# A change to a kernel

A Trainium2 kernel in raw Bass. Each change is traced through the code before it is run; then its result is given, and at the end why.

## The inputs

From the reference program:

~~~python
D_MODEL = 1024
BATCH = 1
SEQ = 256
DEPTH = 2
GRID_W = 64
MEM_LEN = 256
HEAD_DIM = 64
DA_HEADS = 4
DA_VDIM = 2 * HEAD_DIM
DA_QK = DA_HEADS * 2 * HEAD_DIM
DA_V = DA_HEADS * DA_VDIM
Q_BLOCK = 128
NA_HEADS = 8
NA_W = NA_HEADS * HEAD_DIM
NA_WIN_ROWS = 8
NA_WIN_COLS = 16
NA_QCOLS = 16
NA_KCOLS = 32
SC_W = 512
SC_K = 3
N_BRANCH = 3
BRANCH_W = 512
IN_SPLITS = (DA_QK, DA_QK, DA_V, NA_W, NA_W, NA_W, SC_W, SC_W, SC_W, N_BRANCH * D_MODEL)
IN_COLS = 7680
XA_HEADS = 4
XA_DIM = D_MODEL // XA_HEADS
D_FF = 2816
FFN_K = 3
ROPE_THETA = 10000.0
LN_EPS = 1e-5
D_MIX = D_MODEL
GLA_HEADS = 4
GLA_DK = 64
GLA_DV = 128
GLA_QK = GLA_HEADS * GLA_DK
GLA_WIDTH = GLA_HEADS * GLA_DV
GLA_LOWRANK = 16
GLA_TAU = 16.0
GLA_CHUNK = 64
SSD_HEADS = 8
SSD_HEADDIM = 64
SSD_WIDTH = SSD_HEADS * SSD_HEADDIM
SSD_GROUPS = 2
SSD_STATE = 64
SSD_BC = SSD_GROUPS * SSD_STATE
SSD_CONV = 4
SSD_CONV_DIM = SSD_WIDTH + 2 * SSD_BC
SSD_CHUNK = 128
D_FF_2 = 3584
N_EXPERTS = 8
TOP_K = 2
EPS = 1e-6
def setup_inputs(seed=0):
    out = dict(first_inputs(seed))
    for name, value in second_inputs(seed + 1).items():
        if name != "x":
            out[name + "_2"] = value
    return out
def setup_inputs(seed=0):
    import zlib
    import numpy as np
    out = dict(_drawn_inputs(seed))
    spreads = {}
    factors = {'lam_q1': 3.766,
     'lam_q2': 4.191,
     'lam_k2': 5.825,
     'subln_g': 8.0,
     'rpb': 8.0,
     'ffn_conv_b': 7.385,
     'norm1_w_2': 3.745,
     'gla_a_b_2': 5.076,
     'gla_norm_w_2': 8.0,
     'conv_b_2': 6.269,
     'ssd_norm_w_2': 26.762,
     'norm2_w_2': 3.473,
     'final_norm_w_2': 23.072,
     'd_skip_2': 30.057}
    for name, (base, spread) in spreads.items():
        noise = np.random.default_rng([zlib.crc32(name.encode()), seed]).standard_normal(out[name].shape)
        drawn = base * np.exp(spread * noise) if base else spread * noise
        out[name] = __import__('jax').numpy.asarray(drawn.astype(out[name].dtype))
    for name, factor in factors.items():
        out[name] = (out[name] * factor).astype(out[name].dtype)
    return out
~~~

## The kernel

This version passes the check below. Parts that the changes do not touch are left out, as marked.

~~~python
import math
from contextlib import ExitStack, contextmanager
import numpy as np
import concourse.bass as bass
from concourse import mybir
F32 = mybir.dt.float32
F32R = mybir.dt.float32r
ALU = mybir.AluOpType
ACT = mybir.ActivationFunctionType
AX = mybir.AxisListType
P = 128
TOK = 256
D = 1024
KD = D // P
# ... lines 15 to 17 left out
CH = 2048
CW = CH // KD
# ... lines 20 to 22 left out
ETILES = EC // P
# ... lines 24 to 33 left out
    def __init__(self, eng, own, given=()):
        self.eng, self.own, self.last = eng, own, own
        self.here, self.followed = {s.name: 1 for s in given}, set()
    def now(self, sem):
        return self.here.get(sem.name, 0)
    def bump(self, sem, by=1):
        self.followed.add(sem.name)
        self.here[sem.name] = self.here.get(sem.name, 0) + by
    def next(self, sem, by=1):
        self.bump(sem, by)
        return self.now(sem)
    def count(self, sem):
        self.last = sem if sem is not None else self.own
        self.bump(self.last)
        return self.last
# ... lines 49 to 58 left out
C_ID, C_ROT, C_COS, C_SIN, C_TRI, C_BAN, C_DIAG, C_WIN, C_HALF, C_EPS1, C_EPS2, C_ONE, C_IOTA = (
    0, 128, 256, 512, 768, 896, 1024, 1152, 1216, 1218, 1219, 1220, 1221)
C_ALL = C_IOTA + P
A_LNG, A_LNB, A_SUB, A_SCW, A_FF, A_LAM0, A_LAM1, A_LAMV = 0, 24, 48, 49, 61, 149, 150, 151
A_ALL = A_LAMV + 256
B_N1, B_N2, B_ADA, B_AB, B_GN, B_CW, B_CB, B_DTB, B_ALOG, B_DS, B_SN = 0, 8, 16, 64, 66, 67, 91, 97, 105, 113, 117
# ... lines 65 to 95 left out
def program(nc, io):
    w_in, w_branch, w_mix, xa_q, xa_kv, xa_o, ffn_in, ffn_out = (
        io[n] for n in ("w_in", "w_branch", "w_mix_out", "xa_q", "xa_kv", "xa_o", "ffn_w_in", "ffn_w_out"))
    with ExitStack() as ctx:
        def sb(name, *shape, dt=F32):
            return ctx.enter_context(nc.sbuf_tensor(name, [P, *shape], dt))
        def sem(name):
            return ctx.enter_context(nc.semaphore(name))
        def tiles(ap, k):
            return ap.rearrange("p (k t) -> p k t", k=k)
        def spread(ap, k):
            return ap.rearrange("p (o t) -> p o t", o=1).broadcast_to([P, k, ap.shape[1]])
        ring_head = sb("ring_head", 6, CH)
        xT = sb("xT", KD, TOK)
        work = sb("work", 2 * CH)
        yT = tiles(work[:, 0:CH], KD)
        merged = tiles(work[:, CH:2 * CH], KD)
        bias = work[:, 0:3072].rearrange("p (h j c) -> p h j c", h=8, j=6)
        memT = sb("memT", KD, TOK)
        kb = sb("kb", 4, TOK)
# ... lines 116 to 120 left out
        probs = sb("probs", 2, 512)
        const = sb("const", C_ALL)
        ones = sb("ones", P)
# ... lines 124 to 126 left out
        std = sb("std", TOK)
# ... lines 128 to 137 left out
        dta, route, second = (sb(n, 2, 8) for n in ("dta", "route", "second"))
        cumt = sb("cumt", 24)
# ... lines 140 to 148 left out
        with ExitStack() as loads:
            ring_tail = in_scope(loads, "ring_tail", SLOTS - 6, CH)
            with ExitStack() as mixer:
                qa, ka, qb, gb, gc, hc = (in_scope(mixer, n, 4, TOK) for n in ("qa", "ka", "qb", "gb", "gc", "hc"))
                va, vb = (in_scope(mixer, n, 2, 512) for n in ("va", "vb"))
                qhalf = [[in_scope(mixer, f"qhalf{a}{m}", 4, TOK) for m in range(2)] for a in range(2)]
# ... lines 155 to 164 left out
        ident = const[:, C_ID:C_ID + P]
        rot = const[:, C_ROT:C_ROT + P]
        tri = const[:, C_TRI:C_TRI + P]
        half = [const[:, C_HALF + m:C_HALF + m + 1] for m in range(2)]
        eps1, eps2, one = (const[:, c:c + 1] for c in (C_EPS1, C_EPS2, C_ONE))
        banks = ctx.enter_context(nc.psum_tensor("bank", [P, 8, 512], F32))
        bank = [banks[:, b, :] for b in range(8)]
        alr = scores[:, 1, 0:TOK]
        half_kv = probsT[:, :, :, :, :].rearrange("p a b c t -> p (a b c t)")
        qe = [tiles(half_kv[:, 512 * m:512 * m + 512], 2) for m in range(2)]
# ... lines 175 to 182 stand in the diff
        seg = flat[:, CH:2 * CH].rearrange("p (c h t) -> p c h t", c=2, h=8)
        xw = kb[:, 0:2, :].rearrange("p k t -> p (k t)")
        dtraw, dtabs, dt, aexp, wtail = (small[:, c:c + n] for c, n in ((0, 16), (16, 16), (32, 16), (48, 8), (56, 8)))
        logit, best, placef, pair = small[:, 0:16], small[:, 16:32], small[:, 32:48], small[:, 48:56]
        htok = work[:, CH:2 * CH].rearrange("p (t d) -> p t d", t=2)
        ye = memT[:, 4:8, :].rearrange("p k t -> p (k t)")
        select, weigh = (tiles(kb[:, i, :], 2) for i in range(2))
# ... lines 190 to 195 left out
        bank_full = [sem(f"bank_full{b}") for b in range(8)]
        bank_free = [sem(f"bank_free{b}") for b in range(8)]
        tensor_step, vector_step, scalar_step, pool_step = (sem(n + "_step") for n in ("tensor", "vector", "scalar", "pool"))
        inputs_in, mem_in, par_in, bias_in, par2_in = (sem(n) for n in ("inputs_in", "mem_in", "par_in", "bias_in", "par2_in"))
        windows_out = sem("windows_out")
        x_ready, y_ready, mean_ready, centred = sem("x_ready"), sem("y_ready"), sem("mean_ready"), sem("centred")
        x_pieces, y_pieces = sem("x_pieces"), sem("y_pieces")
# ... lines 203 to 207 left out
        heads_ready, merged_ready, lam_dot, lam_exp = sem("heads_ready"), sem("merged_ready"), sem("lam_dot"), sem("lam_exp")
# ... lines 209 to 219 left out
            "part_hi", "part_done", "gate_silu", "turn_ready", "turned", "eact_hi_ready", "eact_ready"))
        gather_full, gather_hi, gather_free = sem("gather_full"), sem("gather_hi"), sem("gather_free")
# ... lines 222 to 234 stand in the diff
            return (7 + 2 * c) % SLOTS
        def fills(u):
            return range(4 * (u // 3) + u % 3, 4 * (u // 3) + u % 3 + 1 + u % 3 // 2)
        def gate_rows(k):
            n, br = (k - 12) // 3, (0, 2, 1)[(k - 12) % 3]
# ... lines 240 to 246 stand in the diff
                with f.trip(per):
                    up(1, 2 * i + 1)
# ... lines 249 to 400 left out
        def _(pe):
            f = Follow(pe, tensor_step, free)
            turn, spent = [0], []
            def mm(out, lhsT, rhs, start, stop, done=None, **kw):
                ins = nc.tensor.matmul(out, lhsT, rhs, start=start, stop=stop, **kw)
                if done is not None:
                    ins.then_inc(f.count(done), 1)
                elif spent:
                    ins.then_inc(f.count(w_used[spent.pop()]), 1)
            def chunk(k=KD, n=CW, slot=None, pieces=1):
                s = turn[0] % SLOTS if slot is None else slot
                turn[0] += 1
                pe.wait_ge(w_loaded[s], f.next(w_loaded[s], 16 * pieces))
                return tiles(ring(s)[:, 0:k * n], k), s
            def open_bank(b):
                pe.wait_ge(bank_free[b], f.now(bank_free[b]))
                f.bump(bank_free[b])
            def piece(t, pieces, ready):
                if t == 6:
                    pe.wait_ge(ready, f.next(ready))
                elif t % 2 == 0:
                    pe.wait_ge(pieces, f.next(pieces))
            def by_features(b, x, w, k, done, normed=False):
# ... lines 424 to 430 stand in the diff
                w, s = chunk(k)
                open_bank(b)
                by_features(b, x, w, k, bank_full[b], normed)
                spent.append(s)
            def tokens(b, x):
                w, s = chunk()
                open_bank(b)
                for j in range(2):
                    for t in range(KD):
                        mm(bank[b][:, j * CW:(j + 1) * CW], x[:, t, j * P:(j + 1) * P], w[:, t, :],
                           t == 0, t == KD - 1, bank_full[b] if (j, t) == (1, KD - 1) else None)
                spent.append(s)
# ... lines 443 to 452 left out
            def taken(b):
                pe.wait_ge(bank_free[b], f.now(bank_free[b]))
# ... lines 455 to 533 left out
            for l in range(DEPTH):
                with f.trip(LAYER1):
# ... lines 536 to 650 left out
                    f.bump(x_ready)
                    ffn(FF1 // CW, FFN1_TRIP)
# ... lines 653 to 656 left out
            f.bump(x_ready)
            f.bump(x_pieces, 3)
# ... lines 659 to 684 stand in the diff
                    for j in range(4):
                        ins = nc.tensor.transpose(bank[2 + t][:, j * P:(j + 1) * P], qb[:, j, t * P:(t + 1) * P], ident)
                    ins.then_inc(f.count(bank_full[2 + t]), 1)
# ... lines 688 to 711 stand in the diff
                        h = 2 * j + m
                        for a in range(2):
                            at = m * TOK + a * P
                            mm(bank[j][:, at:at + P], va[:, a, h * P:(h + 1) * P], att[:, a, h, :], True, False,
                               skip_group_check=True)
                            for n in range(max(1, 2 * a), 2 * a + 2):
# ... lines 718 to 767 stand in the diff
                var_piece(3)
                spread_rstd()
                if l == 0:
                    ffn(FF2 // CW, FFN2_TRIP)
                else:
                    w, s = chunk(KD, 8)
                    open_bank(0)
# ... lines 775 to 781 left out
                    for q in range(4):
                        open_bank(4 + q)
                        for i in range(4):
                            ins = nc.tensor.transpose(bank[4 + q][:, i * P:(i + 1) * P],
# ... lines 786 to 885 left out
        def _(dve):
# ... lines 887 to 889 left out
            def pairs(b):
                return tiles(bank[b][:, :], 2)
            def take(b, dst, src=None):
                dve.wait_ge(bank_full[b], f.next(bank_full[b]))
                v.tensor_copy(dst, pairs(b) if src is None else src).then_inc(f.count(bank_free[b]), 1)
# ... lines 895 to 1095 left out
            def rms_gain(l, which, done=None):
                v.scalar_tensor_tensor(gain[:, :], mods[:, l, 24 * which + 8:24 * which + 16], 1.0,
                                       par2[l][:, 8 * which:8 * which + 8], ALU.add, ALU.mult).then_inc(f.count(done), 1)
            def add_gated(l, which, n, b, done):
                for i in range(2):
                    k = 2 * n + i
                    v.scalar_tensor_tensor(xT[:, k, :], pairs(b)[:, i, :], mods[:, l, 24 * which + 16 + k:24 * which + 17 + k],
                                           xT[:, k, :], ALU.mult, ALU.add).then_inc(f.count(done if i else vector_step), 1)
            dve.wait_ge(par2_in, f.next(par2_in, 80))
            for l in range(DEPTH):
                v.tensor_tensor(mods[:, l, :], mods[:, l, :], par2[l][:, B_ADA:B_ADA + 48], ALU.add).then_inc(f.count(vector_step), 1)
            for l in range(DEPTH):
                p2 = par2[l]
# ... lines 1109 to 1121 stand in the diff
                for tap in (3, 2, 1, 0):
                    s = 3 - tap
                    for j in range(6):
                        w = p2[:, B_CW + 6 * tap + j:B_CW + 6 * tap + j + 1]
                        if s == 0:
                            ins = v.tensor_scalar(dst[j], raw[j], w, p2[:, B_CB + j:B_CB + j + 1], ALU.mult, ALU.add)
                        else:
# ... lines 1129 to 1138 stand in the diff
                v.scalar_tensor_tensor(dt, dtraw, 0.0, dtabs, ALU.max, ALU.add).then_inc(f.count(vector_step), 1)
                dve.wait_ge(f.last, f.now(f.last))
                v.scalar_tensor_tensor(dta[:, :, :], tiles(dt, 2), -1.0, spread(aexp, 2), ALU.mult, ALU.mult).then_inc(f.count(dta_ready), 1)
                dve.wait_ge(decay_ln, f.next(decay_ln))
                v.scalar_tensor_tensor(z, z, 0.0, tiles(scores[:, 0, :], 2), ALU.min, ALU.subtract).then_inc(f.count(vector_step), 1)
# ... lines 1144 to 1146 left out
                run = probs[:, 0, :].rearrange("p (n c) -> p n c", c=64)
                zc = z.rearrange("p j (n c) -> p (j n) c", c=64)
                for n in range(8):
                    ins = v.tensor_tensor_scan(run[:, n, :], one.to_broadcast([P, 64]), zc[:, n, :], 0.0, ALU.mult, ALU.add)
                ins.then_inc(f.count(vector_step), 1)
# ... lines 1152 to 1157 stand in the diff
                v.scalar_tensor_tensor(qs, qa[:, 0:2, :], 0.125, grow2, ALU.mult, ALU.mult).then_inc(f.count(vector_step), 1)
                v.tensor_tensor(ke, qa[:, 2:4, :], shrink, ALU.mult).then_inc(f.count(vector_step), 1)
                dve.wait_ge(f.last, f.now(f.last))
                for m in range(2):
# ... lines 1162 to 1210 stand in the diff
                dve.wait_ge(bank_full[1], f.next(bank_full[1]))
                for c in range(2):
# ... lines 1213 to 1246 stand in the diff
                    if l == 0 and n in (1, 2):
                        split_low(n - 1, n - 1)
                rms_gain(l, 1)
                normed(xT, gain, mods[:, l, 24:32] if l == 0 else None)
                if l == 0:
                    dense(lambda p, i: f.bump(gate_full[p]), FF2 // CW, FFN2_TRIP)
                else:
                    take(0, tiles(logit, 2), tiles(bank[0][:, 0:16], 2))
# ... lines 1255 to 1261 left out
                    v.tensor_tensor(pair[:, 0:2], b2[:, :, 1], b2[:, :, 0], ALU.subtract).then_inc(f.count(route_in), 1)
# ... lines 1263 to 1369 left out
        def _(eng):
            f = Follow(eng, scalar_step, free)
            a = nc.scalar
            def take(b, dst, src=None):
                eng.wait_ge(bank_full[b], f.next(bank_full[b]))
                a.copy(dst, tiles(bank[b][:, :], 2) if src is None else src).then_inc(f.count(bank_free[b]), 1)
# ... lines 1376 to 1436 left out
            for _ in range(DEPTH):
                with f.trip(LAYER1):
# ... lines 1439 to 1483 left out
                    for k in range(KD):
                        ins = a.activation(xT[:, k, :], yT[:, k, :], ACT.Identity, bias=par[:, A_LNB + 8 + k:A_LNB + 9 + k])
                    ins.then_inc(f.count(x_ready), 1)
                    def silu_conv(p):
                        eng.wait_ge(conv_ready[p], f.next(conv_ready[p]))
                        a.activation(silu[:, p, :, :], conva[:, p, :, :], ACT.Silu).then_inc(f.count(silu_ready[p]), 1)
# ... lines 1490 to 1492 left out
            def silu_gate(p):
                a.activation(silu[:, p, :, :], tiles(bank[2 * p][:, :], 2), ACT.Silu).then_inc(f.count(silu_ready[p]), 1)
            f.bump(x_ready, -1)
            for l in range(DEPTH):
                if l == 0:
                    norm(eps2, xT, x_ready, False)
                else:
                    norm(eps2, xT, added, True, (0, 2))
                biased(yT, mods[:, l, 0:8], y_pieces, y_ready)
                eng.wait_ge(conv_in, f.next(conv_in))
# ... lines 1503 to 1537 stand in the diff
                if l == 0:
                    biased(x_hi, mods[:, l, 24:32], x_hi_ready, x_hi_ready)
                    dense(silu_gate, FF2 // CW, FFN2_TRIP)
                else:
                    biased(yT, mods[:, l, 24:32], y_pieces, y_ready)
                    eng.wait_ge(route_in, f.next(route_in))
                    a.activation(pair[:, 0:2], pair[:, 0:2], ACT.Exp).then_inc(f.count(pair_exp), 1)
                    for q in range(4):
                        take(4 + q, htok[:, q // 2, 512 * (q % 2):512 * (q % 2) + 512], bank[4 + q][:, :])
                    def high(c, done):
                        kind, step, i = PARTS[c]
                        n = 2 * EC if kind != "down" else D * (min(2 * i + 2, ETILES) - 2 * i)
                        if done > 0:
                            eng.wait_ge(part_done, done)
# ... lines 1552 to 1647 left out
        for at, value in ((B_N1, columns(np.asarray(i["norm1_w_2"])[l])), (B_N2, columns(np.asarray(i["norm2_w_2"])[l])),
                          (B_ADA, columns(np.asarray(i["ada_b_2"])[l])), (B_AB, columns(np.asarray(i["gla_a_b_2"])[l])),
                          (B_GN, columns(np.asarray(i["gla_norm_w_2"])[l])), (B_CW, columns(np.asarray(i["conv_w_2"])[l])),
                          (B_CB, columns(np.asarray(i["conv_b_2"])[l])), (B_DTB, rows(np.asarray(i["dt_bias_2"])[l])),
                          (B_ALOG, rows(np.asarray(i["a_log_2"])[l])),
                          (B_DS, columns(np.repeat(np.asarray(i["d_skip_2"])[l], 64))),
# ... lines 1654 to 1660 left out
def kernel(**inputs):
# ... lines 1662 to 1665 left out
    io = {n: nc.dram_tensor(f"in_{n}", a.shape, F32, kind="ExternalInput").ap() for n, a in arrays.items()}
    io["out"] = nc.dram_tensor("outT", (D, TOK), F32, kind="ExternalOutput").ap()
    io["windows"] = nc.dram_tensor("windows", (DEPTH, 64, 8, 7, 127), F32, kind="Internal").ap()
# ... lines 1669 to 1671 left out
~~~

## The check

Each version is built for the chip and then run in the instruction-level simulator with its race detector on. The run must end, and the outputs must be finite and agree with the reference within bounds. A version can fail by a data race, a semaphore race, a deadlock, NaN or inf, wrong values, a read of memory that it has not written, or a refusal by the build. The simulator fills memory that was never written with NaN and refuses most reads of bytes that still belong to an earlier tile.

## Change 1, to the kernel above

~~~diff
--- before.py
+++ after.py
@@ -175,8 +175,9 @@
         ke, ktail = (tiles(half_kv[:, c:c + 512], 2) for c in (1024, 1536))
         ktok = [hc[:, 2 * m:2 * m + 2, :] for m in range(2)]
         att = flat[:, 4096:5120].rearrange("p (a h t) -> p a h t", a=2, h=4)
-        states = work[:, 0:768].rearrange("p (n j v) -> p n j v", n=3, j=2)
-        cmg, btok, state = tiles(work[:, 768:1280], 2), work[:, 1280:1408], work[:, 1408:1920]
+        spare = [[qhalf[a][m][:, :, :].rearrange("p k t -> p (k t)") for m in range(2)] for a in range(2)]
+        states = spare[0][0][:, 0:768].rearrange("p (n j v) -> p n j v", n=3, j=2)
+        cmg, btok, state = tiles(spare[0][1][:, 0:512], 2), spare[0][1][:, 512:640], spare[1][0][:, 0:512]
         osq = memT[:, 4:8, :]
         cme = memT[:, 0:4, :].rearrange("p k t -> p (k t)").rearrange("p (h t) -> p h t", h=8)
         cumr, ecum = flat[:, 0:CH], flat[:, 5120:6144]
@@ -222,13 +223,14 @@
         ffn_summed, out_done = sem("ffn_summed"), sem("out_done")
         alr_ready, decay_in, decay_exp, decay_ln, cum_ready, cum_exp, gla_in = (sem(n) for n in (
             "alr_ready", "decay_in", "decay_exp", "decay_ln", "cum_ready", "cum_exp", "gla_in"))
-        normed_sq, normed_std = sem("normed_sq"), sem("normed_std")
+        normed_sq, normed_sum, normed_std, normed_inv, dt_in, gates_in = (sem(n) for n in (
+            "normed_sq", "normed_sum", "normed_std", "normed_inv", "dt_in", "gates_in"))
         conv_in, conv_silu, dt_ln, dta_ready, seg_ready, seg_exp, ssd_in, state_in = (sem(n) for n in (
             "conv_in", "conv_silu", "dt_ln", "dta_ready", "seg_ready", "seg_exp", "ssd_in", "state_in"))
         back_full, back_free, result_full, result_free, part_taken = (sem(n) for n in (
             "back_full", "back_free", "result_full", "result_free", "part_taken"))
-        proj_ready, pair_exp, pair_ready, route_in, chosen_ready, crowd_ready, select_ready, final_step = (sem(n) for n in (
-            "proj_ready", "pair_exp", "pair_ready", "route_in", "chosen_ready", "crowd_ready", "select_ready", "final_step"))
+        pair_exp, pair_ready, route_in, chosen_ready, crowd_ready, select_ready, final_step = (sem(n) for n in (
+            "pair_exp", "pair_ready", "route_in", "chosen_ready", "crowd_ready", "select_ready", "final_step"))
         free = w_used + bank_free + [result_free, down_done]
         block = ctx.enter_context(nc.Block())
         def ada_slot(c):
@@ -240,7 +242,7 @@
             return 8 * br + 2 * n
         def kpn(w):
             return w.rearrange("(k p) n -> p k n", p=P)
-        cuts = [[(1536, 16), (2832, 8)]] + [[(c, CW)] for c in (0, 256, 2064, 2320, 2576, 512, 768, 1024, 1280, 1552, 1808)]
+        cuts = [[(c, CW)] for c in (2064, 2320, 2576)] + [[(1536, 16), (2832, 8)]] + [[(c, CW)] for c in (0, 256, 512, 768, 1552, 1808, 1024, 1280)]
         def ffn_steps(up, down, n, engine, per, f):
             up(0, 0)
             for i in range((n - 1) // 2):
@@ -424,7 +426,7 @@
                 for j in range(2):
                     for t in range(k):
                         if normed and j == 0:
-                            piece(t, x_pieces, x_ready)
+                            piece(t, *((y_pieces, y_ready) if x is yT else (x_pieces, x_ready)))
                         mm(bank[b][:, j * TOK:(j + 1) * TOK], w[:, t, j * P:(j + 1) * P], x[:, t, :],
                            t == 0, t == k - 1, done if (j, t) == (1, k - 1) else None)
             def features(b, x, k=KD, normed=False):
@@ -659,26 +661,37 @@
             for l in range(DEPTH):
                 turn[0] = 0
                 norm_var((0, 2) if l else (4, 6))
+                for b in range(3):
+                    features(b, yT, normed=b == 0)
                 w, s = chunk(KD, 24, pieces=2)
                 open_bank(3)
                 for t in range(KD):
-                    piece(t, y_pieces, y_ready)
                     mm(bank[3][0:16, 0:TOK], w[:, t, 0:16], yT[:, t, :], t == 0, t == KD - 1)
                 for j in range(2):
                     for t in range(KD):
                         mm(bank[3][:, TOK + 8 * j:TOK + 8 * j + 8], yT[:, t, j * P:(j + 1) * P], w[:, t, 16:24],
                            t == 0, t == KD - 1, bank_full[3] if (j, t) == (1, KD - 1) else None)
                 spent.append(s)
-                for b in (0, 1, 2, 3, 0):
+                for b in range(2):
                     features(b, yT)
-                open_bank(1)
+                taken(3)
+                open_bank(2)
                 for j in range(2):
-                    mm(bank[1][:, j * TOK:(j + 1) * TOK], kb[0:16, 2 + l, j * P:(j + 1) * P], alr[0:16, :], True, True,
-                       bank_full[1] if j else None)
-                for b in (2, 3):
-                    tokens(b, yT)
-                for b in range(4):
-                    features(b, yT)
+                    mm(bank[2][:, j * TOK:(j + 1) * TOK], kb[0:16, 2 + l, j * P:(j + 1) * P], alr[0:16, :], True, True,
+                       bank_full[2] if j else None)
+                tokens(6, yT)
+                pe.wait_ge(dta_ready, f.next(dta_ready))
+                open_bank(5)
+                for c in range(2):
+                    mm(bank[5][:, 8 * c:8 * c + 8], tri, dta[:, c, :], True, True)
+                mm(bank[5][:, 16:24], ones[:, :], dta[:, 0, :], True, True, bank_full[5])
+                for q in range(4):
+                    open_bank(q)
+                    for i in range(4):
+                        c, h = q // 2, 4 * (q % 2) + i
+                        mm(bank[q][:, i * P:(i + 1) * P], dta[:, c, h:h + 1].to_broadcast([P, P]), tri, True, True,
+                           bank_full[q] if i == 3 else None)
+                tokens(7, yT)
                 pe.wait_ge(conv_silu, f.next(conv_silu))
                 for t in range(2):
                     open_bank(2 + t)
@@ -688,24 +701,36 @@
                 open_bank(1)
                 nc.tensor.transpose(bank[1][:, 0:P], ka[:, 0, 0:P], ident).then_inc(f.count(bank_full[1]), 1)
                 pe.wait_ge(gla_in, f.next(gla_in))
-                open_bank(1)
+                open_bank(0)
                 for t in range(2):
                     for j in range(2):
-                        ins = nc.tensor.transpose(bank[1][:, (2 * t + j) * P:(2 * t + j + 1) * P], ktail[:, j, t * P:(t + 1) * P], ident)
-                ins.then_inc(f.count(bank_full[1]), 1)
+                        ins = nc.tensor.transpose(bank[0][:, (2 * t + j) * P:(2 * t + j + 1) * P], ktail[:, j, t * P:(t + 1) * P], ident)
+                ins.then_inc(f.count(bank_full[0]), 1)
                 for a in range(2):
                     open_bank(2 + a)
                     for h in range(4):
                         mm(bank[2 + a][:, h * P:(h + 1) * P], ke[:, h // 2, a * P:(a + 1) * P],
                            qe[h % 2][:, h // 2, a * P:(a + 1) * P], True, True, bank_full[2 + a] if h == 3 else None)
-                taken(1)
+                pe.wait_ge(ssd_in, f.next(ssd_in))
+                open_bank(1)
+                for c in range(2):
+                    for g in range(2):
+                        mm(bank[1][:, (2 * c + g) * P:(2 * c + g + 1) * P], ka[:, 0, c * P:(c + 1) * P], cmg[:, g, c * P:(c + 1) * P],
+                           True, True, bank_full[1] if (c, g) == (1, 1) else None)
+                features(6, yT)
+                taken(0)
                 for j in range(2):
-                    open_bank(j)
+                    open_bank(4 + j)
                     for n in range(3):
                         for m in range(2):
                             h = 2 * j + m
-                            mm(bank[j][64 * m:64 * m + 64, n * P:(n + 1) * P], ktok[n % 2][:, n // 2, h * 64:h * 64 + 64],
-                               va[:, n // 2, h * P:(h + 1) * P], True, True, bank_full[j] if (n, m) == (2, 1) else None)
+                            mm(bank[4 + j][64 * m:64 * m + 64, n * P:(n + 1) * P], ktok[n % 2][:, n // 2, h * 64:h * 64 + 64],
+                               va[:, n // 2, h * P:(h + 1) * P], True, True, bank_full[4 + j] if (n, m) == (2, 1) else None)
+                pe.wait_ge(state_in, f.next(state_in))
+                open_bank(2)
+                mm(bank[2][:, :], btok, xw, True, True, bank_full[2])
+                features(7, yT)
+                taken(5)
                 for j in range(2):
                     open_bank(j)
                     for m in range(2):
@@ -718,50 +743,60 @@
                                 at = m * TOK + n * 64
                                 mm(bank[j][:, at:at + 64], states[:, n - 1, j, :], qe[m][:, j, n * 64:n * 64 + 64],
                                    False, n == 2 * a + 1, bank_full[j] if (m, n) == (1, 3) else None, skip_group_check=True)
-                pe.wait_ge(normed_sq, f.next(normed_sq))
-                for j in range(2):
-                    open_bank(4 + j)
-                    for m in range(2):
-                        mm(bank[4 + j][:, m * TOK:(m + 1) * TOK], ones[:, :], osq[:, 2 * j + m, :], True, True,
-                           bank_full[4 + j] if m else None)
-                pe.wait_ge(dta_ready, f.next(dta_ready))
-                for q in range(4):
-                    open_bank(q)
-                    for i in range(4):
-                        c, h = q // 2, 4 * (q % 2) + i
-                        mm(bank[q][:, i * P:(i + 1) * P], dta[:, c, h:h + 1].to_broadcast([P, P]), tri, True, True,
-                           bank_full[q] if i == 3 else None)
-                open_bank(0)
-                for c in range(2):
-                    mm(bank[0][:, 8 * c:8 * c + 8], tri, dta[:, c, :], True, True)
-                mm(bank[0][:, 16:24], ones[:, :], dta[:, 0, :], True, True, bank_full[0])
-                pe.wait_ge(ssd_in, f.next(ssd_in))
-                open_bank(1)
-                for c in range(2):
-                    for g in range(2):
-                        mm(bank[1][:, (2 * c + g) * P:(2 * c + g + 1) * P], ka[:, 0, c * P:(c + 1) * P], cmg[:, g, c * P:(c + 1) * P],
-                           True, True, bank_full[1] if (c, g) == (1, 1) else None)
-                pe.wait_ge(state_in, f.next(state_in))
-                open_bank(2)
-                mm(bank[2][:, :], btok, xw, True, True, bank_full[2])
                 pe.wait_ge(pair_ready, f.next(pair_ready))
                 for j in range(2):
-                    open_bank(j)
+                    open_bank(2 + j)
                     for i in range(2):
                         for m in range(2):
                             h = 4 * j + 2 * i + m
                             for c in range(2):
-                                out = bank[j][64 * m:64 * m + 64, i * TOK + c * P:i * TOK + (c + 1) * P]
+                                out = bank[2 + j][64 * m:64 * m + 64, i * TOK + c * P:i * TOK + (c + 1) * P]
                                 mm(out, vb[:, c, h * 64:h * 64 + 64], seg[:, c, h, :], True, c == 0, skip_group_check=True)
                             mm(out, state[:, h * 64:h * 64 + 64], cme[:, h, :], False, True,
-                               bank_full[j] if (i, m) == (1, 1) else None, skip_group_check=True)
+                               bank_full[2 + j] if (i, m) == (1, 1) else None, skip_group_check=True)
+                features(6, yT)
                 pe.wait_ge(normed_sq, f.next(normed_sq))
-                open_bank(4)
-                for j in range(4):
-                    mm(bank[4][:, 0:TOK], ones[:, :], hc[:, j, :], j == 0, j == 3, bank_full[4] if j == 3 else None)
+                for h in range(4):
+                    for t in range(2):
+                        mm(bank[4][:, 2 * h + t:2 * h + t + 1], osq[:, h, t * P:(t + 1) * P], ones[:, 0:1], True, True,
+                           normed_sum if (h, t) == (3, 1) else None)
+                pe.wait_ge(normed_sq, f.next(normed_sq))
+                for t in range(2):
+                    for j in range(4):
+                        mm(bank[5][:, t:t + 1], hc[:, j, t * P:(t + 1) * P], ones[:, 0:1], j == 0, j == 3,
+                           normed_sum if (j, t) == (3, 1) else None)
+                pe.wait_ge(normed_inv, f.next(normed_inv))
+                for j in range(2):
+                    open_bank(4 + j)
+                    for i in range(4):
+                        mm(bank[4 + j][:, i * P:(i + 1) * P], std[:, 16 + 4 * j + i:17 + 4 * j + i].to_broadcast([P, P]), ident, True, True,
+                           bank_full[4 + j] if i == 3 else None)
+                pe.wait_ge(normed_inv, f.next(normed_inv))
+                open_bank(3)
+                for t in range(2):
+                    mm(bank[3][:, t * P:(t + 1) * P], std[:, 24 + t:25 + t].to_broadcast([P, P]), ident, True, True,
+                       bank_full[3] if t else None)
+                features(7, yT)
+                def half_out(n, w, tops, begin, done=None):
+                    for t in tops:
+                        for j in range(2):
+                            last = done is not None and (t, j) == (tops[-1], 1)
+                            mm(bank[n][:, j * TOK:(j + 1) * TOK], w[:, t, j * P:(j + 1) * P], merged[:, t, :],
+                               begin and (t, j) == (tops[0], 0), done is not None and t == tops[-1], done if last else None,
+                               skip_group_check=True)
+                pe.wait_ge(merged_ready, f.next(merged_ready))
+                outs = []
+                for n in range(2):
+                    outs.append(chunk())
+                    open_bank(n)
+                    half_out(n, outs[n][0], range(4, 8), True)
                 pe.wait_ge(merged_ready, f.next(merged_ready))
                 for n in range(4):
-                    features(n, merged)
+                    if n < 2:
+                        half_out(n, outs[n][0], range(4), False, bank_full[n])
+                        spent.append(outs[n][1])
+                    else:
+                        features(n, merged)
                     f.bump(bank_free[n], -1)
                     if n:
                         var_piece(n - 1)
@@ -1109,13 +1144,8 @@
                 dve.wait_ge(f.last, f.now(f.last))
                 rms_gain(l, 0)
                 normed(xT, gain)
-                dve.wait_ge(bank_full[3], f.next(bank_full[3]))
-                v.tensor_tensor(tiles(dtraw, 2), tiles(bank[3][:, TOK:TOK + 16], 2), spread(p2[:, B_DTB:B_DTB + 8], 2), ALU.add).then_inc(f.count(vector_step), 1)
-                dve.wait_ge(f.last, f.now(f.last))
-                v.scalar_tensor_tensor(dtabs, dtraw, -1.0, dtraw, ALU.mult, ALU.max).then_inc(f.count(vector_step), 1)
-                v.tensor_copy(alr[0:16, :], bank[3][0:16, 0:TOK]).then_inc(f.count(bank_free[3]), 1)
-                for c, dst in enumerate([qa[:, 0:2, :], qa[:, 2:4, :], hc[:, 0:2, :], hc[:, 2:4, :], kb[:, 0:2, :]]):
-                    take(c % 4, dst)
+                for c, dst in enumerate([hc[:, 0:2, :], hc[:, 2:4, :], kb[:, 0:2, :]]):
+                    take(c, dst)
                 dve.wait_ge(f.last, f.now(f.last))
                 raw = [hc[:, j, :] for j in range(4)] + [kb[:, j, :] for j in range(2)]
                 dst = [qb[:, j, :] for j in range(4)] + [ka[:, j, :] for j in range(2)]
@@ -1129,10 +1159,17 @@
                             ins = v.scalar_tensor_tensor(dst[j][:, s:TOK], raw[j][:, 0:TOK - s], w, dst[j][:, s:TOK], ALU.mult, ALU.add)
                     ins.then_inc(f.count(conv_in if tap == 0 else vector_step), 1)
                     dve.wait_ge(f.last, f.now(f.last))
-                dve.wait_ge(bank_full[1], f.next(bank_full[1]))
+                dve.wait_ge(bank_full[3], f.next(bank_full[3]))
+                v.tensor_tensor(tiles(dtraw, 2), tiles(bank[3][:, TOK:TOK + 16], 2), spread(p2[:, B_DTB:B_DTB + 8], 2), ALU.add).then_inc(f.count(vector_step), 1)
+                dve.wait_ge(f.last, f.now(f.last))
+                v.scalar_tensor_tensor(dtabs, dtraw, -1.0, dtraw, ALU.mult, ALU.max).then_inc(f.count(dt_in), 1)
+                v.tensor_copy(alr[0:16, :], bank[3][0:16, 0:TOK]).then_inc(f.count(bank_free[3]), 1)
+                for c in range(2):
+                    take(c, qa[:, 2 * c:2 * c + 2, :])
+                dve.wait_ge(bank_full[2], f.next(bank_full[2]))
                 z = ka[:, 2:4, :]
                 for j in range(2):
-                    v.tensor_scalar(z[:, j, :], pairs(1)[:, j, :], p2[:, B_AB + j:B_AB + j + 1], None, ALU.add).then_inc(f.count(bank_free[1] if j else vector_step), 1)
+                    v.tensor_scalar(z[:, j, :], pairs(2)[:, j, :], p2[:, B_AB + j:B_AB + j + 1], None, ALU.add).then_inc(f.count(bank_free[2] if j else vector_step), 1)
                 dve.wait_ge(f.last, f.now(f.last))
                 v.scalar_tensor_tensor(tiles(scores[:, 0, :], 2), z, -1.0, z, ALU.mult, ALU.max).then_inc(f.count(decay_in), 1)
                 dve.wait_ge(dt_ln, f.next(dt_ln))
@@ -1152,6 +1189,26 @@
                 dve.wait_ge(f.last, f.now(f.last))
                 v.tensor_tensor(scores[:, 1, :].rearrange("p (n c) -> p n c", c=64), run[:, :, 63:64].broadcast_to([P, 8, 64]), run,
                                 ALU.subtract).then_inc(f.count(cum_ready), 1)
+                dve.wait_ge(conv_silu, f.next(conv_silu))
+                for g in range(2):
+                    v.tensor_scalar(cmg[:, g, :], ka[:, 1, :], half[g], None, ALU.mult).then_inc(f.count(ssd_in if g else vector_step), 1)
+                v.memset(att, 0.0).then_inc(f.count(vector_step), 1)
+                take(5, cumt[:, :], bank[5][:, 0:24])
+                dve.wait_ge(f.last, f.now(f.last))
+                v.scalar_tensor_tensor(wtail, cumt[:, 16:24], float(D), cumt[:, 0:8], ALU.mult, ALU.subtract).then_inc(f.count(vector_step), 1)
+                for q in range(4):
+                    if q < 2:
+                        dve.wait_ge(bank_full[q], f.next(bank_full[q]))
+                        cum = bank[q]
+                    else:
+                        cum = cumr[:, q * 512:(q + 1) * 512]
+                        take(q, cum, bank[q][:, :])
+                        dve.wait_ge(f.last, f.now(f.last))
+                    for i in range(4):
+                        c, h = q // 2, 4 * (q % 2) + i
+                        v.scalar_tensor_tensor(seg[:, c, h, :], cum[:, i * P:(i + 1) * P], cumt[:, 8 * c + h:8 * c + h + 1],
+                                               const[:, C_BAN:C_BAN + P], ALU.subtract, ALU.add).then_inc(
+                                                   f.count(seg_ready if (q, i) == (3, 3) else bank_free[q] if q < 2 and i == 3 else vector_step), 1)
                 dve.wait_ge(cum_exp, f.next(cum_exp))
                 grow2, shrink, tail = tiles(probs[:, 1, :], 2), tiles(scores[:, 0, :], 2), tiles(scores[:, 1, :], 2)
                 qs = tiles(probs[:, 0, :], 2)
@@ -1162,49 +1219,17 @@
                     v.tensor_scalar(qe[m], qs, half[m], None, ALU.mult).then_inc(f.count(vector_step), 1)
                 v.tensor_tensor(ktail, qa[:, 2:4, :], tail, ALU.mult).then_inc(f.count(gla_in), 1)
                 for t in range(2):
-                    take(2 + t, va[:, :, t * CW:(t + 1) * CW])
-                for c, dst in enumerate([gb[:, 0:2, :], gb[:, 2:4, :], gc[:, 0:2, :], gc[:, 2:4, :]]):
-                    take(c, dst)
-                v.memset(att, 0.0).then_inc(f.count(proj_ready), 1)
-                for t in range(2):
                     dve.wait_ge(bank_full[2 + t], f.next(bank_full[2 + t]))
                     v.tensor_tensor(tiles(vb[:, t, :], 8), tiles(bank[2 + t][:, :], 8),
                                     dt[:, 8 * t:8 * t + 8].rearrange("p (h o) -> p h o", o=1).broadcast_to([P, 8, 64]), ALU.mult).then_inc(f.count(bank_free[2 + t]), 1)
                 take(1, btok, bank[1][:, 0:P])
-                dve.wait_ge(bank_full[1], f.next(bank_full[1]))
+                dve.wait_ge(bank_full[0], f.next(bank_full[0]))
                 for m in range(2):
-                    v.tensor_scalar(ktok[m], pairs(1), half[m], None, ALU.mult).then_inc(f.count(bank_free[1] if m else vector_step), 1)
+                    v.tensor_scalar(ktok[m], pairs(0), half[m], None, ALU.mult).then_inc(f.count(bank_free[0] if m else vector_step), 1)
                 allow = const[:, C_DIAG:C_DIAG + P].bitcast(mybir.dt.uint32)
                 for a in range(2):
                     dve.wait_ge(bank_full[2 + a], f.next(bank_full[2 + a]))
                     v.copy_predicated(att[:, a, :, :], spread(allow, 4), tiles(bank[2 + a][:, :], 4)).then_inc(f.count(bank_free[2 + a]), 1)
-                for j in range(2):
-                    dve.wait_ge(bank_full[j], f.next(bank_full[j]))
-                    for n in range(3):
-                        new = bank[j][:, n * P:(n + 1) * P]
-                        if n == 0:
-                            ins = v.tensor_copy(states[:, 0, j, :], new)
-                        else:
-                            at = j * TOK + n * 64 + 63
-                            ins = v.scalar_tensor_tensor(states[:, n, j, :], states[:, n - 1, j, :], probs[:, 1, at:at + 1], new, ALU.mult, ALU.add)
-                        ins.then_inc(f.count(bank_free[j] if n == 2 else vector_step), 1)
-                        dve.wait_ge(f.last, f.now(f.last))
-                for j in range(2):
-                    take(j, merged[:, 2 * j:2 * j + 2, :])
-                dve.wait_ge(f.last, f.now(f.last))
-                v.tensor_tensor(osq, merged[:, 0:4, :], merged[:, 0:4, :], ALU.mult).then_inc(f.count(normed_sq), 1)
-                for q in range(4):
-                    take(q, cumr[:, q * 512:(q + 1) * 512], bank[q][:, :])
-                take(0, cumt[:, :], bank[0][:, 0:24])
-                dve.wait_ge(f.last, f.now(f.last))
-                for c in range(2):
-                    for h in range(8):
-                        at = (8 * c + h) * P
-                        v.scalar_tensor_tensor(seg[:, c, h, :], cumr[:, at:at + P], cumt[:, 8 * c + h:8 * c + h + 1],
-                                               const[:, C_BAN:C_BAN + P], ALU.subtract, ALU.add).then_inc(f.count(vector_step), 1)
-                v.scalar_tensor_tensor(wtail, cumt[:, 16:24], float(D), cumt[:, 0:8], ALU.mult, ALU.subtract).then_inc(f.count(seg_ready), 1)
-                for g in range(2):
-                    v.tensor_scalar(cmg[:, g, :], ka[:, 1, :], half[g], None, ALU.mult).then_inc(f.count(ssd_in if g else vector_step), 1)
                 dve.wait_ge(seg_exp, f.next(seg_exp))
                 v.tensor_tensor(tiles(xw, 8), tiles(vb[:, 0, :], 8), wtail.rearrange("p (h o) -> p h o", o=1).broadcast_to([P, 8, 64]),
                                 ALU.mult).then_inc(f.count(state_in), 1)
@@ -1213,34 +1238,55 @@
                     for g in range(2):
                         s = seg[:, c, 4 * g:4 * g + 4, :]
                         v.tensor_tensor(s, s, spread(bank[1][:, (2 * c + g) * P:(2 * c + g + 1) * P], 4), ALU.mult).then_inc(f.count(bank_free[1] if (c, g) == (1, 1) else vector_step), 1)
-                take(2, state, bank[2][:, :])
                 for g in range(2):
                     v.tensor_tensor(cme[:, 4 * g:4 * g + 4, :], tiles(ecum, 8)[:, 4 * g:4 * g + 4, :], spread(cmg[:, g, P:TOK], 4),
-                                    ALU.mult).then_inc(f.count(pair_ready if g else vector_step), 1)
-                dve.wait_ge(normed_std, f.next(normed_std))
-                v.reciprocal(osq[:, 0:2, :], osq[:, 0:2, :]).then_inc(f.count(vector_step), 1)
+                                    ALU.mult).then_inc(f.count(vector_step), 1)
                 for j in range(2):
-                    dve.wait_ge(bank_full[j], f.next(bank_full[j]))
+                    dve.wait_ge(bank_full[4 + j], f.next(bank_full[4 + j]))
+                    for n in range(3):
+                        new = bank[4 + j][:, n * P:(n + 1) * P]
+                        if n == 0:
+                            ins = v.tensor_copy(states[:, 0, j, :], new)
+                        else:
+                            at = j * TOK + n * 64 + 63
+                            ins = v.scalar_tensor_tensor(states[:, n, j, :], states[:, n - 1, j, :], probs[:, 1, at:at + 1], new, ALU.mult, ALU.add)
+                        ins.then_inc(f.count(bank_free[4 + j] if n == 2 else vector_step), 1)
+                        dve.wait_ge(f.last, f.now(f.last))
+                dve.wait_ge(bank_full[2], f.next(bank_full[2]))
+                v.tensor_copy(state, bank[2][:, :]).then_inc(f.count(pair_ready), 1)
+                f.bump(bank_free[2])
+                for j in range(2):
+                    take(j, merged[:, 2 * j:2 * j + 2, :])
+                dve.wait_ge(f.last, f.now(f.last))
+                v.tensor_tensor(osq, merged[:, 0:4, :], merged[:, 0:4, :], ALU.mult).then_inc(f.count(normed_sq), 1)
+                for j in range(2):
+                    dve.wait_ge(bank_full[2 + j], f.next(bank_full[2 + j]))
                     for i in range(2):
                         t = 2 * j + i
-                        v.scalar_tensor_tensor(merged[:, 4 + t, :], qb[:, t, :], p2[:, B_DS + t:B_DS + t + 1], pairs(j)[:, i, :],
-                                               ALU.mult, ALU.add).then_inc(f.count(bank_free[j] if i else vector_step), 1)
+                        v.scalar_tensor_tensor(merged[:, 4 + t, :], qb[:, t, :], p2[:, B_DS + t:B_DS + t + 1], pairs(2 + j)[:, i, :],
+                                               ALU.mult, ALU.add).then_inc(f.count(bank_free[2 + j] if i else vector_step), 1)
                 dve.wait_ge(f.last, f.now(f.last))
+                dve.wait_ge(gates_in, f.next(gates_in))
                 v.tensor_tensor(merged[:, 4:8, :], merged[:, 4:8, :], gc[:, :, :], ALU.mult).then_inc(f.count(vector_step), 1)
                 dve.wait_ge(f.last, f.now(f.last))
                 v.tensor_tensor(hc[:, :, :], merged[:, 4:8, :], merged[:, 4:8, :], ALU.mult).then_inc(f.count(normed_sq), 1)
-                v.reciprocal(osq[:, 2:4, :], osq[:, 2:4, :]).then_inc(f.count(vector_step), 1)
-                dve.wait_ge(f.last, f.now(f.last))
-                v.scalar_tensor_tensor(merged[:, 0:4, :], merged[:, 0:4, :], p2[:, B_GN:B_GN + 1], osq, ALU.mult, ALU.mult).then_inc(f.count(vector_step), 1)
-                dve.wait_ge(f.last, f.now(f.last))
-                v.tensor_tensor(merged[:, 0:4, :], merged[:, 0:4, :], gb[:, :, :], ALU.mult).then_inc(f.count(vector_step), 1)
-                dve.wait_ge(normed_std, f.next(normed_std))
-                v.reciprocal(std[:, :], std[:, :]).then_inc(f.count(vector_step), 1)
-                dve.wait_ge(f.last, f.now(f.last))
+                for at, n in ((4, 8), (12, 2)):
+                    dve.wait_ge(normed_std, f.next(normed_std))
+                    v.reciprocal(std[:, at + 12:at + 12 + n], std[:, at:at + n]).then_inc(f.count(normed_inv), 1)
+                for j in range(2):
+                    dve.wait_ge(bank_full[4 + j], f.next(bank_full[4 + j]))
+                    v.scalar_tensor_tensor(merged[:, 2 * j:2 * j + 2, :], merged[:, 2 * j:2 * j + 2, :], p2[:, B_GN:B_GN + 1], pairs(4 + j),
+                                           ALU.mult, ALU.mult).then_inc(f.count(bank_free[4 + j]), 1)
+                dve.wait_ge(bank_full[3], f.next(bank_full[3]))
                 for j in range(4):
-                    ins = v.scalar_tensor_tensor(merged[:, 4 + j, :], merged[:, 4 + j, :], p2[:, B_SN + j:B_SN + j + 1], std[:, :],
+                    ins = v.scalar_tensor_tensor(merged[:, 4 + j, :], merged[:, 4 + j, :], p2[:, B_SN + j:B_SN + j + 1], bank[3][:, 0:TOK],
                                                  ALU.mult, ALU.mult)
                 ins.then_inc(f.count(merged_ready), 1)
+                f.bump(bank_free[3])
+                for j in range(2):
+                    dve.wait_ge(gates_in, f.next(gates_in))
+                    m = merged[:, 2 * j:2 * j + 2, :]
+                    v.tensor_tensor(m, m, gb[:, 2 * j:2 * j + 2, :], ALU.mult).then_inc(f.count(merged_ready if j else vector_step), 1)
                 for n in range(4):
                     dve.wait_ge(bank_full[n], f.next(bank_full[n]))
                     add_gated(l, 0, n, n, added)
@@ -1503,35 +1549,43 @@
                 a.activation(qb[:, :, :], qb[:, :, :], ACT.Silu).then_inc(f.count(scalar_step), 1)
                 a.activation(ka[:, 0:2, :], ka[:, 0:2, :], ACT.Silu).then_inc(f.count(conv_silu), 1)
                 a.activation(aexp, par2[l][:, B_ALOG:B_ALOG + 8], ACT.Exp).then_inc(f.count(scalar_step), 1)
+                eng.wait_ge(dt_in, f.next(dt_in))
                 a.activation(dtabs, dtabs, ACT.Exp, scale=-1.0).then_inc(f.count(scalar_step), 1)
                 eng.wait_ge(decay_in, f.next(decay_in))
                 a.activation(scores[:, 0, :], scores[:, 0, :], ACT.Exp, scale=-1.0).then_inc(f.count(scalar_step), 1)
                 eng.wait_ge(f.last, f.now(f.last))
                 a.activation(dtabs, dtabs, ACT.Ln, bias=one).then_inc(f.count(dt_ln), 1)
                 a.activation(scores[:, 0, :], scores[:, 0, :], ACT.Ln, bias=one).then_inc(f.count(decay_ln), 1)
+                a.preload_act_table(ACT.Exp)
+                take(6, va[:, :, 0:CW])
                 eng.wait_ge(cum_ready, f.next(cum_ready))
                 a.activation(probs[:, 1, :], probs[:, 0, :], ACT.Exp).then_inc(f.count(scalar_step), 1)
                 a.activation(scores[:, 0, :], probs[:, 0, :], ACT.Exp, scale=-1.0).then_inc(f.count(scalar_step), 1)
                 a.activation(scores[:, 1, :], scores[:, 1, :], ACT.Exp).then_inc(f.count(cum_exp), 1)
-                a.preload_act_table(ACT.Silu)
-                eng.wait_ge(proj_ready, f.next(proj_ready))
-                a.activation(gb[:, :, :], gb[:, :, :], ACT.Silu).then_inc(f.count(scalar_step), 1)
-                a.activation(gc[:, :, :], gc[:, :, :], ACT.Silu).then_inc(f.count(scalar_step), 1)
-                a.preload_act_table(ACT.Sqrt)
-                for j in range(2):
-                    take(4 + j, osq[:, 2 * j:2 * j + 2, :])
-                eng.wait_ge(f.last, f.now(f.last))
-                a.activation(osq, osq, ACT.Sqrt, bias=eps2, scale=float(D // P)).then_inc(f.count(normed_std), 1)
                 eng.wait_ge(seg_ready, f.next(seg_ready))
                 a.activation(flat[:, CH:2 * CH], flat[:, CH:2 * CH], ACT.Exp).then_inc(f.count(scalar_step), 1)
                 a.activation(ecum, cumr[:, 1024:2048], ACT.Exp).then_inc(f.count(scalar_step), 1)
                 a.activation(wtail, wtail, ACT.Exp).then_inc(f.count(seg_exp), 1)
+                take(7, va[:, :, CW:2 * CW])
+                take(6, gc[:, 0:2, :])
+                take(7, gc[:, 2:4, :])
+                eng.wait_ge(f.last, f.now(f.last))
+                a.preload_act_table(ACT.Silu)
+                a.activation(gc[:, :, :], gc[:, :, :], ACT.Silu).then_inc(f.count(gates_in), 1)
+                take(6, gb[:, 0:2, :])
+                eng.wait_ge(f.last, f.now(f.last))
+                a.activation(gb[:, 0:2, :], gb[:, 0:2, :], ACT.Silu).then_inc(f.count(gates_in), 1)
                 a.preload_act_table(ACT.Sqrt)
-                take(4, std[:, :], bank[4][:, 0:TOK])
+                eng.wait_ge(normed_sum, f.next(normed_sum))
+                a.activation(std[:, 4:12], bank[4][:, 0:8], ACT.Sqrt, bias=eps2, scale=1.0 * D // P).then_inc(f.count(normed_std), 1)
+                eng.wait_ge(normed_sum, f.next(normed_sum))
+                a.activation(std[:, 12:14], bank[5][:, 0:2], ACT.Sqrt, bias=eps2, scale=2.0).then_inc(f.count(normed_std), 1)
+                a.preload_act_table(ACT.Silu)
+                take(7, gb[:, 2:4, :])
                 eng.wait_ge(f.last, f.now(f.last))
-                a.activation(std[:, :], std[:, :], ACT.Sqrt, bias=eps2, scale=2.0).then_inc(f.count(normed_std), 1)
+                a.activation(gb[:, 2:4, :], gb[:, 2:4, :], ACT.Silu).then_inc(f.count(gates_in), 1)
                 if l == 0:
-                    eng.wait_ge(merged_ready, f.now(merged_ready) + 1)
+                    eng.wait_ge(merged_ready, f.now(merged_ready) + 2)
                     split_high(0, 0)
                     split_high(1, 1)
                 norm(eps2, xT, added)
~~~

### Trace

1. The diff, hunk by hunk.
 - Views: `states`, `cmg`, `btok`, `state` leave `work` for `qhalf[0][0]`, `qhalf[0][1]`, `qhalf[1][0]`.
 - Semaphores: `normed_sum`, `normed_inv`, `dt_in`, `gates_in` are added; `proj_ready` goes.
 - `cuts`: the order of the w_in pieces changes.
 - `by_features`: piece semaphores are chosen by `x is yT`.
 - PE, second layer: new order over banks 0-7, variance by one-column products, `half_out`.
 - DVE: conv first, seg before GLA, reciprocals on `std` columns.
 - ACT: copies from banks 6 and 7, gates in two parts.

2. Views. `work[:, 0:CH]` is yT and `work[:, CH:]` is merged. Before, `states` overlaid yT, so yT had to be dead by then; now `features(6, yT)` and `features(7, yT)` run late, and the new homes avoid yT. `qhalf[a][m]` is 4×256 = 1024 columns: 768, 512, 640 and 512 all fit. Are the qhalf tensors alive? They are entered in `mixer`, the same scope as `qa`, `hc`, `gb`, which this phase uses as well. `cme` is memT[0:4] and `osq` memT[4:8], both kept.

3. `cuts` against PE. Chunks: 2064, 2320, 2576 are `features` 0,1,2 (conv x, x, BC); the 24-column chunk with `pieces=2`; 0 and 256 are features 0,1 (q, k); 512 and 768 are tokens 6 and 7 (v); 1552 and 1808 are features 6,7 (gc); 1024 and 1280 are features 6,7 (gb). Total 3+1+2+2+2+2 = 12, as before. ACT takes bank 6 to va, bank 7 to va, 6 and 7 to gc, 6 to gb, 7 to gb: the same order. Does gc as z at 1552 match? SSD's in-projection starts at 1552 with 512 columns of z, then 768 conv columns at 2064, then dt at 2832. Before, features order 1024,1280→gb and 1552,1808→gc, consistent.

4. Ring turn: `chunk` advances once per w_in chunk and per output chunk; the two `half_out` chunks come before features 2 and 3, so order holds. Each pushes its slot to `spent`, used at the next `mm` without `done`. In features(7,yT), `spent.append(s)`, then the half_out mm with done None pops it: correct. `spent.pop()` takes the last; could two sit there? After n=0 `half_out(..., False, bank_full[0])`, spent=[s0]; next is `half_out(1, ...)` whose first mm pops s0, though var_piece code may pop it earlier. For n=0 nothing, `var_piece` only if n. Then `var_piece(0)`, at n=1, pops s1. One at a time. The release of s0 is on a later PE instruction, after the last read in PE order. Fine.

5. `piece` on y: the old loop called `piece(t, y_pieces, y_ready)` in the dt chunk; now `features(0, yT, normed=True)` with `x is yT`. Is `yT` the identical object? The call passes the name `yT` in the same closure, so identity holds. Other normed calls pass other tiles, except possibly one with yT that formerly used x semaphores; the left-out lines may hold one. ffn at `l == 0` reads x_hi according to ACT `biased(x_hi, …)`, and first-layer normed features read xT. Nothing printed shows a clash.

6. Bank hand-off, first part. PE: 0,1,2 (conv), 3 (dt), 0,1 (q,k), `taken(3)`, 2 (decay). DVE: take 0,1,2; conv; bank 3 freed by the alr copy; take 0, 1 to qa; bank 2. `taken(3)` waits for bank_free[3] at `f.now` without bump, so alr is written before the product reads `alr`; the earlier dtraw read and dtabs precede in DVE order. The free count on the alr copy is later than the dtraw read by in-order DVE. `alr` is scores[:,1]; scores[:,0] is written later by decay.

7. alr overwrite: `scores[:, 1]` is rewritten after `cum`, which follows bank_full[2], the product's increment. Closed.

8. `dt_in`: DVE's dtabs increments it; ACT waits before `Exp`. `dt_ln` waited in DVE after decay_in, before `scalar_tensor_tensor(dt...)`. ACT needs decay_in before it; DVE issues decay_in before waiting. No cycle. ACT `aexp` reads only par2; aexp overwrites small[:,48:56], whose last reader `pair` belongs to the earlier layer's end; unchanged.

9. dta to PE. DVE increments `dta_ready` before `decay_ln`; PE runs tokens(6) first, which needs its loaded chunk and bank_free[6]. Then bank 5 gets cumt, and banks 0..3 cumr. Bank 0,1 free by qa takes, 2 by z, 3 by alr. DVE, after cum_ready, waits `conv_silu`: the ACT increments it once per layer; PE also waits. Both Follow copies count their own. `cmg` reads ka[:,1] and `half`, ssd_in on g=1. `memset att` then `take(5)`. Does att (flat 4096:5120) overlap seg (flat 2048:4096) or ecum (5120:6144)? No.

10. `seg` before GLA: is flat otherwise in use by half_kv? half_kv is probsT, `flat` unprinted; if flat were scores-like memory the views 0:6144 would be shared as before. `cumr` = flat[0:2048]; for q≥2 the take writes 1024:2048. ecum reads `cumr[:, 1024:2048]`, exactly those. For q<2 the seg op reads PSUM `bank[q]` and `cumt` pointer and const: one PSUM tensor, legal. The free on i==3: `bank_free[q]`. For q=3, i=3: `seg_ready`; vector in order, and ACT's Exp waits seg_ready. wtail was computed before, then ACT Exp on wtail, seg_exp. The wtail completion is earlier on DVE than seg_ready. Each DVE instruction completes in order per strict FIFO.

11. Read-after-write: `take(5)` then `dve.wait_ge(f.last...)` where last is bank_free[5]. wtail uses cumt. Good. In q=2, take's last is bank_free[2], waited. f.last after the memset is superseded by take; the memset att is not waited directly before `copy_predicated`, but many later DVE waits come between: the wait for bank_free[5] counts a later instruction of the same FIFO queue.

12. dta, cumt WAR: tensor use of `dta` ends before bank_full[3]. cumt in next layer rewritten later. Fine.

13. GLA: cum_exp wait, qs, ke, qe, ktail, gla_in. ACT order: decay_ln, take(6), cum_ready, exps, cum_exp, seg_ready. ACT take(6) needs PE tokens(6), which PE runs before waiting on dta. No cycle. PE tokens(7) follows cumr products; open_bank(7) free. ACT take(7) comes after seg_ready. Then PE conv_silu, banks 2,3 vb transposes: open_bank waits bank_free[2],[3]. Bank 3's take frees it in DVE. Good. bank 1: freed at q=1; btok. bank 0 open: freed at q=0; ktok.

14. DVE takes: banks 2,3 (vb), btok 1, ktok 0, att 2,3. PE order: 2,3,1,gla_in,0,2,3. gla_in precedes in DVE. ktok aliases hc, written after conv raw reads of hc are complete. vb needs dt. btok in `qhalf[0][1][512:640]`.

15. PE then ssd_in, bank 1 CB products read ka[:,0] and cmg; open_bank(1) needs the btok take. features(6): bank 6 freed by ACT take(6) of va. `taken(0)` waits ktok copied. Banks 4,5: open_bank(4) — is its free count level from the earlier phase? norm_var uses (4,6) or (0,2), with the bank pairing unprinted; bank 5 was freed by cumt. The products read `va`: who orders va? ACT's take(6)→va[:, :, 0:CW] and take(7). PE's `features(6)` opens bank 6 after ACT's va take 6, so half is ordered. For take(7) of va the free of bank 7 is waited only by `features(7, yT)`, which stands after `pe.wait_ge(state_in...)`, later than the bank 4+j products.

16. Is va's second half read before that? For j=0, h = 0,1: `va[:, n // 2, h*P:(h+1)*P]` columns 0:256, the first half. For j=1, h=2,3: columns 256:512, the half take(7) writes. What orders it? Before: `taken(1)`, after DVE takes. Now `taken(0)` waits DVE's ktok. The DVE ktok follows cum_exp only; ACT issues cum_exp, then waits seg_ready, Exp over 2048 columns, ecum, wtail (seg_exp), then `take(7, va...)`. 17. Does any other wait cover it? `open_bank(5)` waits DVE's cumt copy; ssd_in is DVE before cum_exp; features(6) covers only the earlier ACT take. None descends from take(7). So PE's read of va[:, :, 256:512] and ACT's write of it are unordered.

18. Variance sums. PE writes bank 4[0:8] after normed_sq, which follows DVE's reads of bank 4; ACT reads after `normed_sum`. PE then writes bank 5[0:2], signalled by the second `normed_sum`. Next PE waits `normed_inv` once, which DVE raises after the first `normed_std`, that is, after ACT's read of bank 4 only. Then the loop runs j=0 into bank 4 and j=1 into bank 5 columns 0:512. What orders that write after ACT's `bank[5][:, 0:2]` Sqrt? `open_bank(5)` waits bank_free[5], last raised by the states copy long before. The second `normed_inv`, which does follow that Sqrt, is waited only after this loop.

19. So bank 5 holds a second unordered pair: PE's write over columns 0:2 against ACT's read of them, in the same bank and all quadrants. The Trainium skill's PSUM page says two engines on one bank and quadrant at once raise a collision and that the reader mostly gets wrong data. ACT needs only one more activation after the first, and PE starts bank 4's four products in between, so the two are close in time.

20. Remaining places. `std[:, 16+...]` columns 16:24 and 24:26 are written by the reciprocals (at+12) and read by PE after `normed_inv`; matched. gates: gc first, then gb halves; DVE waits gates_in once for gc, then once per gb half; three increments, three waits. merged_ready counts 2, and PE waits it twice while ACT waits +2. `half_out` starts each bank with begin only on its first product, clearing the bank, as `first_mm` clears a whole bank; columns of j=1 then overwrite on clear bits. No cycle was found.

21. Weighing. Nothing printed points to a hang, a refusal or NaN before the unordered accesses. The va read for h=2,3 is met first; the bank 5 overwrite follows. Both lack a chain of waits on every schedule, whatever the timing, so a race report is the expected first failure. The forecast is a data race.

Verdict before the run: it fails with a data race (chance of passing: 9 in 100).

### Result

The version failed with a data race.

~~~text
RaceCondition: Single-core race (core 0)
READ(va) without proper synchronization with prior op WRITE(va) which is Activation instruction #834, but this READ is only synchronized with Activation instructions through #830.
Prior Instruction I-28599 : ACT TensorCopy wait:S[bank_full7]>=25 out=[dt.float32@va_set+256:[[1024, 128], [512, 2], [1, 256]]] in=[dt.float32@bank_set+3584:[[4096, 128], [1, 512]]]  update:S[bank_free7]++1
Current Instruction I-9342 :  PE Matmult wait:S[bank_free5]>=24 out=[dt.float32@bank_set+2560:[[4096, 64], [1, 128]]] in=[dt.float32@va_set+256:[[1024, 128], [1, 128]], dt.float32@hc_set+128:[[1024, 128], [1, 64]]] start_tensor_calc=True stop_tensor_calc=True tile_size=(128, 64) tile_position=(0, 0) 
~~~

## Why change 1 failed

Another version passed the same check. Against the failing version (the hunks that bear on the fault; 2 others are left out):

~~~diff
--- before.py
+++ after.py
@@ -719,6 +719,7 @@
                            True, True, bank_full[1] if (c, g) == (1, 1) else None)
                 features(6, yT)
                 taken(0)
+                taken(7)
                 for j in range(2):
                     open_bank(4 + j)
                     for n in range(3):
@@ -761,9 +762,10 @@
                         mm(bank[4][:, 2 * h + t:2 * h + t + 1], osq[:, h, t * P:(t + 1) * P], ones[:, 0:1], True, True,
                            normed_sum if (h, t) == (3, 1) else None)
                 pe.wait_ge(normed_sq, f.next(normed_sq))
+                taken(2)
                 for t in range(2):
                     for j in range(4):
-                        mm(bank[5][:, t:t + 1], hc[:, j, t * P:(t + 1) * P], ones[:, 0:1], j == 0, j == 3,
+                        mm(bank[2][:, t:t + 1], hc[:, j, t * P:(t + 1) * P], ones[:, 0:1], j == 0, j == 3,
                            normed_sum if (j, t) == (3, 1) else None)
                 pe.wait_ge(normed_inv, f.next(normed_inv))
                 for j in range(2):
@@ -1252,9 +1255,8 @@
                             ins = v.scalar_tensor_tensor(states[:, n, j, :], states[:, n - 1, j, :], probs[:, 1, at:at + 1], new, ALU.mult, ALU.add)
                         ins.then_inc(f.count(bank_free[4 + j] if n == 2 else vector_step), 1)
                         dve.wait_ge(f.last, f.now(f.last))
-                dve.wait_ge(bank_full[2], f.next(bank_full[2]))
-                v.tensor_copy(state, bank[2][:, :]).then_inc(f.count(pair_ready), 1)
-                f.bump(bank_free[2])
+                take(2, state, bank[2][:, :])
+                grown(1, pair_ready)
                 for j in range(2):
                     take(j, merged[:, 2 * j:2 * j + 2, :])
                 dve.wait_ge(f.last, f.now(f.last))
@@ -1282,11 +1284,11 @@
                     ins = v.scalar_tensor_tensor(merged[:, 4 + j, :], merged[:, 4 + j, :], p2[:, B_SN + j:B_SN + j + 1], bank[3][:, 0:TOK],
                                                  ALU.mult, ALU.mult)
                 ins.then_inc(f.count(merged_ready), 1)
-                f.bump(bank_free[3])
+                dve.wait_ge(f.last, f.now(f.last))
                 for j in range(2):
                     dve.wait_ge(gates_in, f.next(gates_in))
                     m = merged[:, 2 * j:2 * j + 2, :]
-                    v.tensor_tensor(m, m, gb[:, 2 * j:2 * j + 2, :], ALU.mult).then_inc(f.count(merged_ready if j else vector_step), 1)
+                    v.tensor_tensor(m, m, gb[:, 2 * j:2 * j + 2, :], ALU.mult).then_inc(f.count(merged_ready if j else bank_free[3]), 1)
                 for n in range(4):
                     dve.wait_ge(bank_full[n], f.next(bank_full[n]))
                     add_gated(l, 0, n, n, added)
@@ -1579,7 +1584,7 @@
                 eng.wait_ge(normed_sum, f.next(normed_sum))
                 a.activation(std[:, 4:12], bank[4][:, 0:8], ACT.Sqrt, bias=eps2, scale=1.0 * D // P).then_inc(f.count(normed_std), 1)
                 eng.wait_ge(normed_sum, f.next(normed_sum))
-                a.activation(std[:, 12:14], bank[5][:, 0:2], ACT.Sqrt, bias=eps2, scale=2.0).then_inc(f.count(normed_std), 1)
+                a.activation(std[:, 12:14], bank[2][:, 0:2], ACT.Sqrt, bias=eps2, scale=2.0).then_inc(f.count(normed_std), 1)
                 a.preload_act_table(ACT.Silu)
                 take(7, gb[:, 2:4, :])
                 eng.wait_ge(f.last, f.now(f.last))
~~~

The change moved the second half of `va` from DVE to ACT: `take(7, va[:, :, CW:2 * CW])`, which ACT issues after its wait on `seg_ready` and the long exponentials. PE reads that half in the products for `bank[4 + j]` with j=1 through `va[:, n // 2, h * P:(h + 1) * P]`. The message matches: the read starts at `va_set+256` (h=2), its output is at `bank_set+2560` (5 × 512, bank 5), and the write goes from bank 7 to `va_set+256`.

Before that read PE waits on `ssd_in`, bank frees and `taken(0)`. These reach ACT no later than `take(6, va...)` and `cum_exp`, both issued before `take(7, va...)`. PE waits for bank 7's free only in `features(7, yT)`, after the read. The message says the same: synchronized through #830, while the write is #834.

`taken(7)` in the repair waits for the free that this copy raises, before the loop. That is a cure, not a silenced check.

The deciding rule comes from the Trainium skill's overview: engines run in parallel and are ordered only by semaphores. A chip would be harmed too whenever PE runs ahead, since it would use stale `va`. In the kernel before the change DVE copied `va` ahead of the `ktok` writes that PE awaited with `taken(1)`.

The trace in hindsight. The forecast was right, and steps 15 to 17 found the reported pair.

Step 21, "Nothing printed points to a hang, a refusal or NaN before the unordered accesses", holds for the `va` read but is false for the bank 5 overwrite. `v.tensor_copy(state, bank[2][:, :])` raises only `pair_ready`, and `f.bump(bank_free[2])` changes only DVE's own count. PE counted that opening, so `open_bank(2 + j)` would wait for a free that never comes. The same holds for bank 3 before `features(n, merged)`. Both lie after the reported race, and bank 2's lies before the bank 5 overwrite (not run). The repair's `take(2, state, bank[2][:, :])` and its use of `bank_free[3]` supply the frees.

Step 8, "whose last reader `pair` belongs to the earlier layer's end", is false: `pair` is used only when l is not 0, after the last `aexp`.

The missing order in steps 18 and 19 stands, though PE would stop at bank 2 before reaching it (not run); the passing version lacks that fault, having moved those sums to bank 2. Step 5 rested on left-out lines.

To carry over. When a copy moves to another engine, find for each half of its destination the semaphore by which the reader waits for that copy before its first read. When a bank's release is replaced by another semaphore, check that the bank's next opening still gets its increment.
